# A change to a kernel

A Trainium2 kernel in raw Bass. Each change is traced through the code before it is run; then its result is given, and at the end why.

## The inputs

From the reference program:

~~~python
D_MODEL = 1024
BATCH = 1
SEQ = 256
DEPTH = 1
HEAD_DIM = 64
HEADS_DIFF = 4
HEADS_MOBA = 8
N_HEADS_TOTAL = HEADS_DIFF + HEADS_MOBA
DIFF_WIDTH = HEADS_DIFF * 2 * HEAD_DIM
MOBA_WIDTH = HEADS_MOBA * HEAD_DIM
MIX_WIDTH = DIFF_WIDTH + MOBA_WIDTH
IN_PROJ_WIDTH = 3 * MIX_WIDTH
DIFF_Q_BLOCK = 128
MOBA_BLOCK = 256
MOBA_TOPK = 3
MOBA_Q_CHUNK = 16
NUM_BUCKETS = 32
MAX_DISTANCE = 2048
N_GROUPS = 4
EXPERTS_PER_GROUP = 8
N_EXPERTS = N_GROUPS * EXPERTS_PER_GROUP
EXPERTS_PER_TOKEN = 2
EXPERT_HIDDEN = 256
DISPATCH_CHUNK = 256
RMS_EPS = 1e-6
NEG_INF = -1e30
DEPTH_2 = 2
N_A = DEPTH_2 // 2
N_B = DEPTH_2 - N_A
EXPAND = 2
D_INNER = EXPAND * D_MODEL
SSM_HEAD_DIM = 64
SSM_HEADS = D_INNER // SSM_HEAD_DIM
HEADS_PER_GROUP = SSM_HEADS // N_GROUPS
D_STATE = 128
CONV_K = 4
CONV_DIM = D_INNER + 2 * N_GROUPS * D_STATE
IN_PROJ_DIM = 2 * D_INNER + 2 * N_GROUPS * D_STATE + SSM_HEADS
CHUNK = 128
DT_MIN = 0.001
DT_MAX = 0.1
SB_HEAD_DIM = 64
SB_BLOCK = 128
def setup_inputs(seed=0):
    out = dict(first_inputs(seed))
    for name, value in second_inputs(seed + 1).items():
        if name != "x":
            out[name + "_2"] = value
    return out
def setup_inputs(seed=0):
    import zlib
    import numpy as np
    out = dict(_drawn_inputs(seed))
    spreads = {}
    factors = {'lambda_q1': 8.0,
     'moba_q_g': 3.306,
     'moba_k_g': 3.092,
     'm_conv_b_2': 6.623,
     'm_D_2': 2.779,
     'kv_norm_2': 4.254,
     'k_norm_2': 8.0,
     's_norm_2': 4.474,
     'q_norm_2': 8.0,
     'ple_norm_2': 6.426}
    for name, (base, spread) in spreads.items():
        noise = np.random.default_rng([zlib.crc32(name.encode()), seed]).standard_normal(out[name].shape)
        drawn = base * np.exp(spread * noise) if base else spread * noise
        out[name] = __import__('jax').numpy.asarray(drawn.astype(out[name].dtype))
    for name, factor in factors.items():
        out[name] = (out[name] * factor).astype(out[name].dtype)
    return out
~~~

## The kernel

This version passes the check below. Parts that the changes do not touch are left out, as marked.

~~~python
import math
from contextlib import ExitStack
import numpy as np
import concourse.bass as bass
from concourse import mybir
F32 = mybir.dt.float32
R32 = mybir.dt.float32r
I32 = mybir.dt.int32
ALU = mybir.AluOpType
ACT = mybir.ActivationFunctionType
AX = mybir.AxisListType
P = 128
D = 1024
S = 256
TT = S // P
KT = D // P
HD = 64
DIFF_HEADS, MOBA_HEADS = 4, 8
UNITS = DIFF_HEADS + MOBA_HEADS
MAPS = 2 * DIFF_HEADS + MOBA_HEADS
BUCKETS, MAX_DISTANCE = 32, 2048
EXPERTS, GROUPS, PER_GROUP, HIDDEN = 32, 4, 8, 256
SLOTS = 32
QUAD = 4
QUADS = EXPERTS // QUAD
D_INNER, SSM_HEADS, CONV_K = 2048, 32, 4
CONV_TILES = 24
SB_HEADS = 16
# ... lines 29 to 31 left out
RING = 12
UNIT = 2048
UNITS_A = 16
# ... lines 35 to 37 left out
HT_HI_SLOT = 3
ARENA = 19776
# ... lines 40 to 52 left out
def constants():
    a, b = np.arange(P)[:, None], np.arange(P)[None, :]
    parts = {
        "ident": a == b, "tri_le": a <= b, "tri_lt": a < b, "flip": a + b == P - 1,
# ... lines 57 to 70 left out
def two_blocks(nc, d, out):
# ... lines 72 to 74 left out
    with ctx:
        def sb(name, shape, dt=F32):
            return ctx.enter_context(nc.sbuf_tensor(name, shape, dt))
# ... lines 78 to 80 left out
        sb("slab", [P, 16 + RING * UNIT + ARENA + KT * S])
# ... lines 82 to 84 left out
        ring, ring_r = twin("ring", [P, RING, UNIT], 0)
        arena, arena_r = twin("arena", [P, ARENA], RING * UNIT)
        hT, hT_lo = twin("hT", [P, KT, S], RING * UNIT + ARENA)
        hT_hi = ring_r[:, HT_HI_SLOT, :].rearrange("p (a b) -> p a b", a=KT)
# ... lines 89 to 95 stand in the diff
        ga = sb("ga", [P, KT])
        headp = sb("headp", [P, 3, SSM_HEADS])
        nlam = sb("nlam", [P, 1])
        ss = sb("ss", [P, 6, 2, TT])
        rs = sb("rs", [P, 6, TT])
        pbuf = sb("pbuf", [P, TT, 256])
        counts_i = sb("counts_i", [P, 2], I32)
        banks = [ctx.enter_context(nc.psum_tensor(f"bank{i}", [P, 512], F32)) for i in range(8)]
# ... lines 104 to 106 left out
        class Arena:
# ... lines 108 to 111 left out
            def twin(self, *dims):
# ... lines 113 to 115 left out
                return [self.view(a[:, self.at - n:self.at], dims) for a in (arena, arena_r)]
# ... lines 117 to 123 left out
        def over(ap, *dims):
            n = ap.shape[1]
            return ap.unsqueeze(2).to_broadcast([P, n, dims[0]])
        def repeat(ap, n):
            return ap.unsqueeze(1).to_broadcast([P, n, ap.shape[1]])
        def cols(ap, n):
# ... lines 130 to 136 stand in the diff
        v_a = A(TT, D)
        qT_a, kT_a = A(KT, S), A(KT, S)
        hank, hank_lo = A.twin(UNITS, 256)
        _, hank_hi = A.twin(UNITS, 256)
# ... lines 141 to 144 left out
        ssd, rsd = A(UNITS, TT), A(UNITS, TT)
        hss, hrs = A(TT, 8), A(TT, 8)
        lamv = A(4, 64)
        lame = A(2)
# ... lines 149 to 154 stand in the diff
        xg = M(KT, P)
        selwT_q = M(S)
        hpre = M(2, 512)
        sg = M(QUAD, 64)
        hid = M(QUAD, 64)
        dn = M(D)
        rl = M(TT, 36)
        gmx, gex, gsum, gidx = M(TT), M(TT, GROUPS), M(TT), M(TT)
        geq, gc = M(TT, GROUPS), M(TT, GROUPS)
# ... lines 164 to 169 left out
        extra = [arena[:, ARENA - (i + 1) * UNIT:ARENA - i * UNIT] for i in range(EXTRA - 1)]
        extra.append(hT.rearrange("p a b -> p (a b)"))
        B = Arena()
        xc, xc_r = B.twin(CONV_TILES, S)
# ... lines 174 to 181 left out
        dta, dtu, dtw, dtl, dtq, dtv = (cols(seg[:, 0, 64 * i:64 * i + 64], TT) for i in range(6))
# ... lines 183 to 205 left out
        wr = sb("wr", [P, KT, 36])
        wdt = sb("wdt", [P, KT, SSM_HEADS])
        bias_dram = nc.dram_tensor("bias_rows", (UNITS, 384), F32, kind="Internal").ap()
        hi_a, lo_a, hi_w, lo_w, hi_turned, lo_turned, turned2, hi_turned2, lo_turned2, yT_hi_ready, yT_lo_ready, tap_ready = map(
            sem, ("hi_a", "lo_a", "hi_w", "lo_w", "hi_turned", "lo_turned", "turned2", "hi_turned2", "lo_turned2",
                  "yT_hi_ready", "yT_lo_ready", "tap_ready"))
        hank_hi_ready, hank_lo_ready = map(sem, ("hank_hi_ready", "hank_lo_ready"))
        x_loaded, const_loaded, rows_loaded, small_loaded, lam_loaded = map(sem, (
# ... lines 214 to 219 left out
        used_a, used_e, used_b = map(sem, ("used_a", "used_e", "used_b"))
        act_step, dve_step, pool_step = map(sem, ("act_step", "dve_step", "pool_step"))
        gains_ps, gains_ready, lam_sum, lam_exp = map(sem, (
            "gains_ps", "gains_ready", "lam_sum", "lam_exp"))
        ss_ready, hn_ready, turn_ps, turned, x_ready = map(sem, (
# ... lines 225 to 229 left out
        router_ps, exp_in, exp_out, msel_ready, rank_ps, npass_ready = map(
            sem, ("router_ps", "exp_in", "exp_out", "msel_ready", "rank_ps", "npass_ready"))
# ... lines 232 to 280 left out
        assert len(units_a) == UNITS_A and len(units_b) == UNITS_B
# ... lines 282 to 285 left out
        def e_slot(j):
            return (UNITS_A + j) % RING
        def e_full(slot):
            return 16 * (1 + sum(a_slot(n) == slot for n in range(UNITS_A)))
        def e_view(j, odd):
            return extra[j] if odd and j < EXTRA else ring[:, e_slot(j), :]
        def a_slot(n):
            return 4 + (n % SHORT - UNITS_A % SHORT) % SHORT
        def b_slot(n):
            return (UNITS_A + n % SHORT) % RING
        def b_full(n):
            return full_b[n % SHORT], 16 * (n // SHORT + 1)
        SPLIT = [n for n in range(UNITS_B) if n not in (AT_PLE0 + 1, AT_PLE1 + 1)]
        H_KV, H_MOUT = SPLIT.index(AT_KV), SPLIT.index(AT_MOUT)
        H_PLE0, H_SOUT, H_PLE1 = SPLIT.index(AT_PLE0), SPLIT.index(AT_SOUT), SPLIT.index(AT_PLE1)
        class WeightsA:
            split, slot, used, hi_ready, lo_ready = range(UNITS_A), a_slot, used_a, hi_a, lo_a
            def full(n):
                return full_a[a_slot(n)], 16 * (n // SHORT + 1)
        class WeightsB:
            split, slot, used, hi_ready, lo_ready, full = SPLIT, b_slot, used_b, hi_w, lo_w, b_full
        def w_hi(h):
            return ring_r[:, HI_SLOTS[h % 4], :]
        def maps_of(u):
            return [2 * u, 2 * u + 1] if u < DIFF_HEADS else [u + DIFF_HEADS]
# ... lines 311 to 317 stand in the diff
        @block.sync
        def _(sp):
            xin = d["x"][0].rearrange("(t p) n -> t p n", p=P)
            for t in range(TT):
                sp.dma_start(x[:, t, :], xin[t]).then_inc(x_loaded, 16)
            sp.dma_start(cols(ring[:, a_slot(0), :], 4), units_a[0]).then_inc(full_a[a_slot(0)], 16)
            sp.dma_start(consts[:, :], d["consts"]).then_inc(const_loaded, 16)
            for name, n in (("dq", "diff_q_g"), ("dk", "diff_k_g"), ("mq", "moba_q_g"), ("mk", "moba_k_g"),
                            ("sq", "q_norm_2"), ("sk", "k_norm_2")):
                at = GAIN[name]
                sp.dma_start(cols(rows_a[at:at + 1, :], 2), bass.AP(d[n].tensor, 0, [[HD, 1], [0, 2], [1, HD]]))\
                  .then_inc(rows_loaded, 16)
            sp.dma_start(rows_a[GAIN["sub"]:GAIN["sub"] + 1, :], d["diff_sub_g"]).then_inc(rows_loaded, 16)
            for n in range(1, UNITS_A):
                if n == 2:
                    sp.dma_start(tab[0:BUCKETS, :], d["rel_bias"]).then_inc(tab_loaded, 16)
                    sp.dma_start(onehot[0:BUCKETS + 1, :], d["onehot"]).then_inc(tab_loaded, 16)
                    for i, m in enumerate(("lambda_q1", "lambda_k1", "lambda_q2", "lambda_k2")):
                        sp.dma_start(lamv[:, i, :], d[m].to_broadcast([P, HD])).then_inc(lam_loaded, 16)
                    sp.wait_ge(rows_loaded, 16 * ROW_LOADS)
                if n == 6:
                    sp.dma_start(pbuf[:, :, :], d["p_2"][0, 0].rearrange("(t p) n -> p t n", p=P)).then_inc(p_loaded, 16)
                    for i, m in enumerate(("m_dt_bias_2", "m_A_log_2", "m_D_2")):
# ... lines 341 to 351 stand in the diff
                if n == 8:
                    sp.wait_ge(u_ready, 1)
                    sp.dma_start(bias_dram, u_sb[0:UNITS, :]).then_inc(bias_moved, 16)
                if n == 10:
                    sp.wait_ge(bias_moved, 16)
                    sp.dma_start(hank, bass.AP(bias_dram.tensor, 0, [[1, P], [384, UNITS], [1, 256]]))\
                      .then_inc(bias_moved, 16)
                if n >= SHORT:
                    sp.wait_ge(used_a, n - SHORT + 1)
                sp.dma_start(cols(ring[:, a_slot(n), :], 4), units_a[n]).then_inc(full_a[a_slot(n)], 16)
            for j, (v, e) in enumerate(QUAD_UNITS):
                sp.wait_ge(used_a, UNITS_A - SHORT + j + 1 if j < SHORT else min(UNITS_A, UNITS_A - 4 + j - SHORT + 1))
                sp.dma_start(ring[:, e_slot(j), :], v[e]).then_inc(full_a[e_slot(j)], 16)
            for j, (v, e) in enumerate(QUAD_UNITS):
# ... lines 366 to 372 stand in the diff
                  .then_inc(full_x[j] if j < EXTRA else full_a[e_slot(j)], 16)
            sp.wait_ge(npass_ready, 1)
            npass = sp.value_load(counts_i[0:1, 0:1], min_val=1, max_val=S // SLOTS)
            first_free = sp.value_load(counts_i[0:1, 1:2], min_val=QUADS * RING - RING + 1,
                                       max_val=S // SLOTS * QUADS * RING)
            with sp.Fori(1, npass * (QUADS // 2)) as pair:
                for odd in range(2):
                    for j, (v, e) in enumerate(QUAD_UNITS):
                        ago = 2 if j < EXTRA else 1
                        sp.wait_ge(used_e, pair * (2 * RING) + ((odd - ago) * RING + j + 1))
                        src = v[bass.ds((pair % (QUADS // 2)) * (2 * QUAD) + (odd * QUAD + e), 1)]
                        sp.dma_start(e_view(j, odd), src.rearrange("e p n -> (e p) n"))\
                          .then_inc(full_x[j] if odd and j < EXTRA else full_a[e_slot(j)], 16)
            for n in range(UNITS_B):
                if n < SHORT:
                    sp.wait_ge(used_e, first_free + n)
                else:
                    sp.wait_ge(used_b, n - SHORT + 1)
                dst = cols(ring[:, b_slot(n), :], 2 if n in (AT_PLE0 + 1, AT_PLE1 + 1) else 4)
                sp.dma_start(dst, units_b[n]).then_inc(full_b[n % SHORT], 16)
            sp.wait_ge(x_ready, 24)
            sp.dma_start(out[0].rearrange("(t p) n -> p t n", p=P), x[:, :, :]).then_inc(out_stored, 16)
            sp.wait_ge(out_stored, 16)
        @block.scalar
        def _(act):
            chain = [0]
            def link(ins):
                chain[0] += 1
# ... lines 401 to 407 stand in the diff
               .then_inc(rows_loaded, 16)
            act.dma_start(rows_c[0:96, :], d["m_conv_w_2"].rearrange("o j (k p) -> (o j k) p", p=P))\
               .then_inc(rows_loaded, 16)
            def squares(i, halves=(0, 1)):
                for half in halves:
                    for t in range(TT):
                        if i == 0:
                            act.wait_ge(x_loaded, 16 * TT)
                        else:
                            act.wait_ge(x_ready, 4 * i - 4 + 2 * half + t + 1)
                        at = (slice(None), t, slice(512 * half, 512 * half + 512))
                        act.activation(hn[at], x[at], ACT.Square, accum_out=ss[:, i, half, t:t + 1])\
                           .then_inc(ss_ready, 1)
            def hi(*hs, of=WeightsB):
                for h in hs:
                    act.wait_ge(*of.full(of.split[h]))
                    if h >= 4:
                        act.wait_ge(of.used, of.split[h - 4] + 1)
                    act.activation(w_hi(h), ring[:, of.slot(of.split[h]), :], ACT.Copy).then_inc(of.hi_ready, 1)
            def turned_hi(i, halves=(0, 1)):
                for n in range(2 * halves[0], 2 * halves[-1] + 2):
                    half, t = n // 2, n % 2
                    at = (slice(None), slice(4 * half, 4 * half + 4), slice(P * t, P * t + P))
                    act.wait_ge(turned, 4 * i + n + 1)
                    act.activation(hT_hi[at], hT[at], ACT.Copy).then_inc(hi_turned, 1)
            hi(0, of=WeightsA)
            squares(0)
            turned_hi(0)
            hi(1, of=WeightsA)
            act.wait_ge(lam_sum, 1)
            act.activation(lame[:, :], lame[:, :], ACT.Exp).then_inc(lam_exp, 1)
            hi(2, 3, of=WeightsA)
            def project(kinds, used, at, c_act, c_dve, t_ps, t_ready, sq, v, gate, turned_to, i, h0=0,
                        of=WeightsB):
                j = 0
                n_v = n_g = 0
                act.wait_ge(rs_ready, i + 1)
                pend = None
                def copy_turned(jj, dst, gain):
                    for t in range(TT):
                        act.wait_ge(t_ps, 2 * jj + t + 1)
                        src, to = cols(banks[4 + t][:, :], 4), dst[:, :, P * t:P * t + P]
                        if gain is None:
                            act.activation(to, src, ACT.Copy).then_inc(t_ready, 1)
                        else:
                            act.activation(to, src, ACT.Identity, scale=gain).then_inc(t_ready, 1)
                for c, kind in enumerate(kinds):
                    hi(h0 + 2 * c + 4, of=of)
                    act.wait_ge(used, at + 2 * c + 2)
                    for t in range(TT):
                        bank = banks[2 * (c % 2) + t]
                        if kind == "qk":
                            if j >= 1 and t == 0:
                                act.wait_ge(c_dve, 2 * j)
                            act.activation(sq[:, t, :], bank[:, :], ACT.Square, scale=rs[:, i, t:t + 1])\
                               .then_inc(c_act, 1)
                        elif kind == "v":
                            act.activation(v[:, t, 512 * n_v:512 * n_v + 512], bank[:, :], ACT.Identity,
                                           scale=rs[:, i, t:t + 1]).then_inc(c_act, 1)
                        else:
                            act.activation(gate[:, t, 512 * n_g:512 * n_g + 512], bank[:, :], ACT.Silu,
                                           scale=rs[:, i, t:t + 1])\
# ... lines 470 to 475 left out
                    hi(h0 + 2 * c + 5, of=of)
# ... lines 477 to 623 left out
            def embed(i):
                act.wait_ge(pT_ps, i + 1)
                act.activation(pT, cols(banks[6][:, :], 2), ACT.Copy).then_inc(pT_ready, 1)
            def sigmoids(i, at, c):
                act.wait_ge(rs_ready, 4 + 2 * i)
                act.wait_ge(used_b, at + 3 + 2 * c)
                for t in range(TT):
                    if c == 1:
                        act.wait_ge(x_ready, 12 + 8 * i + t + 1)
                    act.activation(sig[:, t, :], banks[2 * c + t][:, :], ACT.Sigmoid,
                                   scale=rs[:, 3 + 2 * i, t:t + 1]).then_inc(sig_ready, 1)
# ... lines 635 to 652 left out
            for n in range(4):
                half, t = n // 2, n % 2
# ... lines 655 to 691 left out
        def _(pool):
# ... lines 693 to 699 left out
            def link(ins):
                chain[0] += 1
                ins.then_inc(pool_step, 1)
                pool.wait_ge(pool_step, chain[0])
            def rsqrt(dst, src, eps, ready, step, done):
                pool.wait_ge(ready, step)
                link(pool.tensor_scalar(dst, src, eps, None, ALU.add))
                pool.tensor_tensor(dst, dst, C("neghalf")[:, 0:src.shape[1]], ALU.pow).then_inc(done, 1)
            def norm(i):
# ... lines 709 to 711 left out
                pool.tensor_tensor(rs[:, i, :], rs[:, i, :], C("neghalf")[:, 0:TT], ALU.pow).then_inc(rs_ready, 1)
                pool.wait_ge(rs_ready, i + 1)
            def project(i, hs, hr, hsum, hroot):
                for j in range(4):
                    for t in range(TT):
# ... lines 717 to 720 left out
                        pool.tensor_scalar(v, v, rs[:, i, t:t + 1], None, ALU.mult).then_inc(hroot, 1)
# ... lines 722 to 728 left out
            for k in range(8):
# ... lines 730 to 732 left out
                if k == 0:
                    pool.wait_ge(small_loaded, 16 * SMALL_LOADS)
                    pool.wait_ge(cb_ready, 2)
                    pool.wait_ge(decay_ready, 1)
                if c == 0:
# ... lines 738 to 740 left out
                    pool.tensor_tensor(cols(xdte, 8), cols(xdt[:, k % 2, :], 8),
                                       over(toend[:, 8 * g:8 * g + 8], HD), ALU.mult).then_inc(xdte_ready, 1)
                for b in range(2):
                    pool.wait_ge(dec_ready, 2 * k + b + 1)
                    v = cols(seg[:, k % 2, 512 * b:512 * b + 512], 4)
                    pool.tensor_tensor(v, v, repeat(cb[:, c, P * g:P * g + P], 4), ALU.mult).then_inc(m_ready, 1)
                pool.tensor_tensor(cols(y, 8), cols(y, 8), over(headp[:, 2, 8 * g:8 * g + 8], HD), ALU.mult)\
# ... lines 748 to 759 left out
        def _(dve):
            chain = [0]
            def link(ins):
                chain[0] += 1
# ... lines 764 to 770 stand in the diff
                for t in range(TT):
                    dve.wait_ge(rs_ready, i + 1)
                    src, dst = x[:, t, :], hn[:, t, :]
                    if permuted:
                        src, dst = src.rearrange("p (j k) -> p k j", k=KT), cols(dst, KT)
                    dve.tensor_scalar(dst, src, rs[:, i, t:t + 1], None, ALU.mult)\
                       .then_inc(hn_ready, 1)
            def lo(*hs, of=WeightsB):
                for h in hs:
                    slot = of.slot(of.split[h])
                    dve.wait_ge(of.hi_ready, h + 1)
                    dve.tensor_tensor(ring_r[:, slot, :], ring[:, slot, :], w_hi(h).bitcast(F32), ALU.subtract)\
                       .then_inc(of.lo_ready, 1)
            def part(n):
                return slice(None), slice(4 * (n // 2), 4 * (n // 2) + 4), slice(P * (n % 2), P * (n % 2) + P)
            def low(i, n):
# ... lines 787 to 798 stand in the diff
                        low(i, n)
                if second is not None:
                    for n in range(2 * halves[0], 2 * halves[-1] + 2):
                        half = n // 2
                        dve.tensor_tensor(hT2[part(n)], cols(banks[bank0 + n % 2][:, :], 4),
                                          over(second[:, 4 * half:4 * half + 4], P), ALU.mult).then_inc(turned2, 1)
            def G(name, n=KT):
                return gcol[:, GAIN[name]:GAIN[name] + n]
            dve.wait_ge(gains_ready, 2)
            lo(0, of=WeightsA)
            turn(0, G("norm1"), split=True)
            lo(1, of=WeightsA)
            for i, a in enumerate(("dq", "mq", "sq")):
                at = GAIN[a]
                link(dve.tensor_scalar(gq[:, i:i + 1], gcol[:, at:at + 1], gcol[:, at + 1:at + 2], 8.0,
                                       ALU.mult, ALU.mult))
            link(dve.memset(ga[:, :], 1.0))
            dve.tensor_scalar(ga[:, 0:4], G("sub", 1).to_broadcast([P, 4]), 1.0 - LAMBDA_INIT, None, ALU.mult)\
               .then_inc(gains_ready, 1)
            dve.wait_ge(gains_ready, 3)
            dve.wait_ge(lam_loaded, 16 * 4)
            for i in range(2):
                link(dve.tensor_tensor(lamv[:, 2 * i, :], lamv[:, 2 * i, :], lamv[:, 2 * i + 1, :], ALU.mult))
                ins = dve.tensor_reduce(lame[:, i:i + 1], lamv[:, 2 * i, :], AX.X, ALU.add)
                if i == 0:
                    link(ins)
            ins.then_inc(lam_sum, 1)
            dve.wait_ge(lam_exp, 1)
            link(dve.tensor_scalar(nlam[:, :], lame[:, 1:2], lame[:, 0:1], -LAMBDA_INIT, ALU.subtract, ALU.add))
            dve.wait_ge(u_ps, 1)
            dve.tensor_copy(u_sb[0:UNITS, :], banks[7][0:UNITS, 0:384]).then_inc(u_ready, 1)
            lo(2, 3, of=WeightsA)
            def project(kinds, c_act, c_dve, t_ps, sq, qk, hs, hr, hsum, hroot, h0=0, of=WeightsB):
                j = 0
                for c, kind in enumerate(kinds):
                    lo(*([h0 + 2 * c + 3] if c else []), h0 + 2 * c + 4, of=of)
                    if of is WeightsA and c == 2:
                        dve.wait_ge(hank_hi_ready, 1)
# ... lines 837 to 841 left out
                    for t in range(TT):
                        dve.wait_ge(c_act, 2 * c + t + 1)
                        dve.tensor_reduce(hs[:, t, :], cols(sq[:, t, :], 8), AX.X, ALU.add).then_inc(hsum, 1)
                    for t in range(TT):
                        dve.wait_ge(hroot, 2 * j + t + 1)
                        dve.tensor_tensor(cols(qk[:, j % 2, t, :], 8), cols(banks[2 * (c % 2) + t][:, :], 8),
                                          over(hr[:, t, :], HD), ALU.mult).then_inc(c_dve, 1)
                    j += 1
                lo(h0 + 2 * len(kinds) + 3, of=of)
            project(["qk", "qk", "v", "qk", "qk", "v"], proj_act, proj_dve, qkT_ps,
                    sq_a, qk_a, hss, hrs, hss_ready, hrs_ready, of=WeightsA)
# ... lines 853 to 859 left out
            def combine(u):
# ... lines 861 to 876 left out
                for t, (lo, hi) in enumerate(parts):
                    pa = probs[:, a % 4, lo:hi]
                    ins = dve.scalar_tensor_tensor(pa, pa, prec[:, a, t:t + 1], probs[:, b % 4, lo:hi],
# ... lines 880 to 897 left out
            for u in range(UNITS + 2):
                if u + 1 < UNITS:
                    maxima(u + 1)
                if u < UNITS:
# ... lines 902 to 904 left out
            turn(1, ga, split=True, bank0=3)
            def add_product(c, bank0, used, at):
                dve.wait_ge(used, at)
                for t in range(TT):
                    xv = x[:, t, 512 * c:512 * c + 512]
# ... lines 910 to 920 stand in the diff
            link(dve.tensor_tensor(geq, gl, over(gmx, 4), ALU.is_equal))
            dve.tensor_tensor(gex, gl, over(gmx, 4), ALU.subtract).then_inc(exp_in, 1)
            link(dve.tensor_tensor(gc, geq, repeat(C("iota_low")[:, 0:4], TT), ALU.mult))
            link(dve.tensor_reduce(gidx, gc, AX.X, ALU.min))
            link(dve.tensor_tensor(geq, repeat(C("iota_low")[:, 0:4], TT), over(gidx, 4), ALU.is_equal))
            link(dve.tensor_scalar(gc, geq, -NEG, NEG, ALU.mult, ALU.add))
            for t in range(TT):
                ins = dve.tensor_tensor(cols(el[:, t, :], GROUPS), cols(rl[:, t, GROUPS:36], GROUPS),
                                        over(gc[:, t, :], PER_GROUP), ALU.add)
            link(ins)
            def pick(vals, mx, oh):
                link(dve.tensor_reduce(mx, vals, AX.X, ALU.max))
                link(dve.tensor_tensor(eq, vals, over(mx, EXPERTS), ALU.is_equal))
                link(dve.tensor_tensor(cand, eq, repeat(C("iota_low"), TT), ALU.mult))
                link(dve.tensor_reduce(i1, cand, AX.X, ALU.min))
                link(dve.tensor_tensor(oh, repeat(C("iota_low"), TT), over(i1, EXPERTS), ALU.is_equal))
# ... lines 937 to 949 left out
            link(dve.tensor_tensor(oh1, oh1, over(w1, EXPERTS), ALU.mult))
            link(dve.tensor_tensor(oh2, oh2, over(w2, EXPERTS), ALU.mult))
# ... lines 952 to 966 left out
            with dve.Fori(0, npass) as r:
# ... lines 968 to 975 left out
                with dve.Fori(0, QUADS) as g:
                    q = r * QUADS + g
                    for b in range(2):
                        dve.wait_ge(gather_ps, q * 2 + (b + 1))
                        dve.tensor_tensor(xg[:, 4 * b:4 * b + 4, :], cols(banks[4 + b][:, :], 4),
                                          over(g2[:, 4 * b:4 * b + 4], P), ALU.mult).then_inc(xg_ready, 1)
# ... lines 982 to 994 left out
            for half in range(2):
                for t in range(TT):
                    dve.tensor_copy(x[:, t, 512 * half:512 * half + 512], banks[2 * t + half][:, :])\
                       .then_inc(x_ready, 1)
            dve.wait_ge(x_ready, 8)
# ... lines 1000 to 1004 left out
            def turned_y(j):
                c, g = j // 4, j % 4
                dve.wait_ge(yT_ps, j + 1)
                dve.tensor_tensor(yT[:, 4 * g:4 * g + 4, P * c:P * c + P], cols(banks[6 + j % 2][:, :], 4),
                                  over(gcol[:, 48 + 4 * g:52 + 4 * g], P), ALU.mult).then_inc(yT_ready, 1)
# ... lines 1010 to 1036 left out
            def conv(ci):
                dve.wait_ge(tap_ready, ci + 1)
                c = XBC_ORDER[ci]
                for tap in range(CONV_K - 2, -1, -1):
                    lag = CONV_K - 1 - tap
                    for k in range(4):
                        tile = 4 * c + k
                        src = banks[2 * (ci % 2) + k // 2][:, 256 * (k % 2):256 * (k % 2) + 256 - lag]
# ... lines 1045 to 1071 left out
            for k in range(8):
# ... lines 1073 to 1079 left out
                dve.tensor_tensor(cols(xdt[:, k % 2, :], 8), cols(banks[k % 2][:, :], 8),
                                  over(dtb[:, c, 8 * g:8 * g + 8], HD), ALU.mult).then_inc(xdt_ready, 1)
# ... lines 1082 to 1106 left out
            def gated(i, c):
                for t in range(TT):
# ... lines 1109 to 1111 left out
                    dve.tensor_tensor(xv, xv, pret[:, t, :], ALU.add).then_inc(x_ready, 1)
# ... lines 1113 to 1124 left out
            for n in range(4):
                half, t = n // 2, n % 2
# ... lines 1127 to 1182 left out
        def _(pe):
            ident = C("ident")
            def turn(i, wait, src=hn, bank0=6, halves=(0, 1)):
                for n in range(2 * halves[0], 2 * halves[-1] + 2):
                    half, t = n // 2, n % 2
                    pe.wait_ge(*wait(n))
                    if n >= 2 or i >= 1:
                        pe.wait_ge(turned, 4 * i + n - 1)
                    if i == 5 and n >= 2:
                        pe.wait_ge(turned2, n - 1)
                    for k in range(4):
                        kt = 4 * half + k
                        ins = pe.transpose(banks[bank0 + n % 2][:, P * k:P * k + P],
                                           src[:, t, P * kt:P * kt + P], ident)
                    ins.then_inc(turn_ps, 1)
            def product(hi, low, bank0, u0, n_units, ready=None, n_kt=None, kt0=0, of=WeightsB,
                        middle=None):
                n_kt = n_kt or 4 * n_units
                for i in range(n_units):
                    h = of.split.index(u0 + i)
                    pe.wait_ge(of.lo_ready, h + 1)
                    if ready is not None:
                        pe.wait_ge(ready[0], ready[1] + 2 * i + 2)
                    wh, wl = cols(w_hi(h), 4), cols(ring_r[:, of.slot(u0 + i), :], 4)
                    for t in range(TT):
                        if t == 1 and middle is not None:
                            middle()
                        for k in range(4):
                            kt = kt0 + 4 * i + k
                            a, b = hi[:, kt, P * t:P * t + P], low[:, kt, P * t:P * t + P]
                            pe.matmul(banks[bank0 + t][:, :], a, wh[:, k, :], start=kt == 0, stop=False)
                            pe.matmul(banks[bank0 + t][:, :], a, wl[:, k, :], start=False, stop=False)
                            ins = pe.matmul(banks[bank0 + t][:, :], b, wh[:, k, :], start=False,
                                            stop=kt == n_kt - 1)
# ... lines 1217 to 1223 stand in the diff
                pe.wait_ge(tab_loaded, 32)
                pe.wait_ge(ones_set, 1)
                pe.wait_ge(turned, 4)
                pe.matmul(banks[7][0:UNITS, 0:384], tab[0:BUCKETS + 1, :], onehot[0:BUCKETS + 1, :],
                          start=True, stop=True).then_inc(u_ps, 1)
            def project(kinds, multiply, c_act, c_dve, t_ps, t_ready, qk):
# ... lines 1230 to 1232 left out
                def turn_qk(jj):
                    for t in range(TT):
# ... lines 1235 to 1237 left out
                        for p in range(4):
                            ins = pe.transpose(banks[4 + t][:, P * p:P * p + P], qk[:, jj % 2, t, P * p:P * p + P],
                                               ident)
                        ins.then_inc(t_ps, 1)
                for c, kind in enumerate(kinds):
# ... lines 1243 to 1252 left out
                        j += 1
                if pend is not None:
                    turn_qk(pend)
            def multiply_a(c, bank0):
# ... lines 1257 to 1266 stand in the diff
            pe.wait_ge(proj_act, 12)
            pe.wait_ge(proj_dve, 8)
            pe.wait_ge(qkT_ready, 8)
            def logits(u):
                for m in maps_of(u):
                    if m >= 4:
                        pe.wait_ge(probs_ready, m - 3)
                    r0, pair, bank = HD * (m % 2), m // 2, banks[LOGIT_BANKS[m % 4]]
                    for t, lo, hi in ((0, 0, 128), (1, 128, 384)):
                        n = hi - lo
                        pe.matmul(bank[:, lo:hi], qT_a[r0:r0 + HD, pair, P * t:P * t + P],
                                  kT_a[r0:r0 + HD, pair, 0:n], start=True, stop=False)
                        pe.matmul(bank[:, lo:hi], flip_r, hank_hi[:, u, 256 - n:256], start=False, stop=False)
                        ins = pe.matmul(bank[:, lo:hi], flip_r, hank_lo[:, u, 256 - n:256], start=False, stop=True)
                    ins.then_inc(logits_ps, 1)
# ... lines 1282 to 1287 stand in the diff
                    if u >= 2:
                        pe.wait_ge(wT_ready, u - 1)
                    m, bank = maps_of(u)[0], banks[3 + u % 2]
# ... lines 1291 to 1298 stand in the diff
                    if v >= 2:
                        pe.wait_ge(y_ready, v - 1)
                    bank, w = banks[5 + v % 2], wT[:, v % 2, :]
# ... lines 1302 to 1304 left out
                    pe.matmul(bank[:, 128:128 + n], w[:, 256:384], v_a[:, 1, at:at + n], start=False, stop=True)\
                      .then_inc(pv_ps, 1)
            turn(1, lambda n: (y_ready, DIFF_HEADS), bank0=3, halves=(0,))
# ... lines 1308 to 1327 stand in the diff
            pe.matmul(b[:, 32:64], C("ones"), msel[:, 0, :], start=True, stop=False)
# ... lines 1329 to 1334 stand in the diff
            pe.sem_inc(scatter_ps, 1)
            pe.sem_inc(selT_ps, 1)
            with pe.Fori(0, npass) as r:
                with pe.Fori(0, QUADS // 2) as pair_i:
                    pair = r * (QUADS // 2) + pair_i
                    for odd in range(2):
# ... lines 1341 to 1343 left out
                        for b in range(2):
                            for k in range(4):
                                kt = 4 * b + k
                                for t in range(TT):
                                    ins = pe.matmul(banks[4 + b][:, P * k:P * k + P], hn[:, t, P * kt:P * kt + P],
# ... lines 1349 to 1407 left out
                        for half in range(2):
                            pe.wait_ge((dn0_ready, dn1_ready)[half], q + 2)
# ... lines 1410 to 1415 left out
            pe.wait_ge(lo_turned, 12)
# ... lines 1417 to 1493 left out
            for k in range(8):
                if k + 1 < 8:
                    step_in(k + 1)
                if k < 6:
                    c, half = 1 + k // 2, k % 2
# ... lines 1499 to 1517 left out
            for g in range(4):
                product(yT_hi, yT_lo, 0, AT_MOUT + g, 1, ready=(yT_lo_ready, 3 + g), n_kt=16, kt0=4 * g,
                        middle=(lambda: turn_y(6 + g)) if g < 2 else None)
# ... lines 1521 to 1527 left out
            def embedding(i, at, x_from):
                base = 12 + 12 * i
                product(hT_hi, hT_lo, 0, at, 1, ready=(lo_turned, base), n_kt=KT,
                        middle=lambda: turn(4 + 3 * i, lambda n: (x_ready, x_from + n + 1), src=x, halves=(1,)))
                pe.wait_ge(*b_full(at + 1))
                w = cols(ring[:, b_slot(at + 1), :], 2)
                for c in range(2):
                    if c == 1:
                        pe.wait_ge(turned, 20 + 12 * i)
# ... lines 1537 to 1552 left out
            def multiply(c, bank0):
                if c == 0:
                    product(hT_hi, hT_lo, bank0, AT_KV, 1, ready=(lo_turned, 16), n_kt=KT,
                            middle=lambda: turn(5, lambda n: (x_ready, 12 + n + 1), src=x, bank0=4, halves=(1,)))
# ... lines 1557 to 1601 left out
            product(hT_hi, hT_lo, 0, AT_SOUT, 1, ready=(lo_turned, 20), n_kt=KT,
                    middle=lambda: turn(6, lambda n: (o_ready, SB_HEADS), halves=(1,)))
            product(hT_hi, hT_lo, 0, AT_SOUT + 1, 1, ready=(lo_turned, 22), n_kt=KT, kt0=4)
            pe.wait_ge(turned, 28)
# ... lines 1606 to 1630 left out
~~~

## The check

Each version is built for the chip and then run in the instruction-level simulator with its race detector on. The run must end, and the outputs must be finite and agree with the reference within bounds. A version can fail by a data race, a semaphore race, a deadlock, NaN or inf, wrong values, a read of memory that it has not written, or a refusal by the build. The simulator fills memory that was never written with NaN and refuses most reads of bytes that still belong to an earlier tile. The race detector takes semaphore waits and drains, with what follows from them, as order. Queue order serves between TensorE's matmuls and transposes, except in the row-tile case below; on another engine it does not order a compute instruction's write after an earlier compute instruction's read, whatever the distance. It also counts as data races, when nothing orders them, two engines on one PSUM bank and 32-partition quadrant, reads included; two matmuls from different row tiles of one tiling mode into one bank and quadrant; and two Pool instructions in which different Q7 cores both read or both write the same 16 partitions, the cores being counted from each operand's start partition. A wait on an engine's compute instruction covers its earlier compute instructions. Most reads of SBUF or PSUM bytes last written under another tensor's name are refused, padding included.

## Change 1, to the kernel above

~~~diff
--- before.py
+++ after.py
@@ -89,7 +89,7 @@
         consts = sb("consts", [P, n_const])
         x = sb("x_residual", [P, TT, D])
         hn = sb("hn", [P, TT, D])
-        gcol = sb("gcol", [P, 96])
+        gcol = sb("gcol", [P, 104])
         ccol = sb("ccol", [P, 96])
         g2 = sb("g2", [P, KT])
         gq = sb("gq", [P, 3])
@@ -130,7 +130,7 @@
             return ap.rearrange("p (a b) -> p a b", a=n)
         GAIN = {"norm1": 0, "m_norm": 8, "kv": 16, "s_norm": 24, "ple0": 32, "ple1": 40,
                 "ynorm": 48, "conv_b": 64, "dq": 88, "dk": 89, "mq": 90, "mk": 91, "sq": 92,
-                "sk": 93, "sub": 94}
+                "sk": 93, "sub": 94, "norm2": 95}
         A = Arena()
         qk_a = A(2, TT, 512)
         sq_a = A(TT, 512)
@@ -149,6 +149,7 @@
         rows_a, rows_c = A(P), A(P)
         u_sb, tab, onehot = A(384), A(UNITS), A(384)
         y_a = hn
+        xT = arena[:, 0:KT * S].rearrange("p (a b) -> p a b", a=KT)
         M = Arena()
         sel = M(TT, EXPERTS * SLOTS)
         selw_q = M(TT, P)
@@ -311,7 +312,7 @@
         def unit_of(m):
             return m // 2 if m < 2 * DIFF_HEADS else m - DIFF_HEADS
         SMALL_LOADS = 10
-        ROW_LOADS = 15
+        ROW_LOADS = 16
         SPLIT_TURNS = [0, 1, 3, 4, 5, 6, 7]
         LOGIT_BANKS = [0, 1, 2, 7]
         block = ctx.enter_context(nc.Block())
@@ -341,11 +342,11 @@
                         sp.dma_start(headp[:, i, :], d[m].to_broadcast([P, SSM_HEADS])).then_inc(small_loaded, 16)
                     sp.dma_start(g2[:, :], d["norm2_g"].rearrange("o (p k) -> (o p) k", k=KT))\
                       .then_inc(small_loaded, 16)
-                    sp.dma_start(wr[:, :, 0:GROUPS], d["router_group"][0].rearrange("(p k) n -> p k n", k=KT))\
+                    sp.dma_start(wr[:, :, 0:GROUPS], d["router_group"][0].rearrange("(k p) n -> p k n", p=P))\
                       .then_inc(small_loaded, 16)
                     for g in range(GROUPS):
                         sp.dma_start(wr[:, :, GROUPS + PER_GROUP * g:GROUPS + PER_GROUP * (g + 1)],
-                                     d["router_expert"][0, g].rearrange("(p k) n -> p k n", k=KT))\
+                                     d["router_expert"][0, g].rearrange("(k p) n -> p k n", p=P))\
                           .then_inc(small_loaded, 16)
                     sp.dma_start(wdt[:, :, :], d["m_in_2"][0][:, 5120:5152].rearrange("(k p) n -> p k n", p=P))\
                       .then_inc(small_loaded, 16)
@@ -366,7 +367,7 @@
                 if j == 0:
                     sp.wait_ge(x_ready, 2)
                 if j == EXTRA - 1:
-                    sp.wait_ge(router_ps, 1)
+                    sp.wait_ge(used_a, UNITS_A)
                 if j >= EXTRA:
                     sp.wait_ge(used_e, j + 1)
                 sp.dma_start(e_view(j, 1), v[QUAD + e])\
@@ -401,7 +402,8 @@
                 ins.then_inc(act_step, 1)
                 act.wait_ge(act_step, chain[0])
             for name, n in (("norm1", "norm1_g"), ("m_norm", "m_norm_2"), ("s_norm", "s_norm_2"),
-                            ("ynorm", "m_ynorm_2"), ("conv_b", "m_conv_b_2"), ("ple0", "ple_norm_2")):
+                            ("ynorm", "m_ynorm_2"), ("conv_b", "m_conv_b_2"), ("ple0", "ple_norm_2"),
+                            ("norm2", "norm2_g")):
                 v = d[n].rearrange("o (k p) -> (o k) p", p=P)
                 act.dma_start(rows_a[GAIN[name]:GAIN[name] + v.shape[0], :], v).then_inc(rows_loaded, 16)
             act.dma_start(rows_a[GAIN["kv"]:GAIN["kv"] + KT, :], d["kv_norm_2"].rearrange("(k p) -> k p", p=P))\
@@ -764,7 +766,7 @@
                 ins.then_inc(dve_step, 1)
                 dve.wait_ge(dve_step, chain[0])
             dve.memset(tab[BUCKETS:BUCKETS + 1, :], 1.0).then_inc(ones_set, 1)
-            for i, (dst, n) in enumerate(((gcol, 95), (ccol, 96))):
+            for i, (dst, n) in enumerate(((gcol, 103), (ccol, 96))):
                 dve.wait_ge(gains_ps, i + 1)
                 dve.tensor_copy(dst[:, 0:n], banks[4 + i][:, 0:n]).then_inc(gains_ready, 1)
             def norm(i, permuted=False):
@@ -787,12 +789,12 @@
                 dve.wait_ge(hi_turned, 4 * SPLIT_TURNS.index(i) + n + 1)
                 dve.tensor_tensor(hT_lo[part(n)], hT[part(n)], hT_hi[part(n)].bitcast(F32), ALU.subtract)\
                    .then_inc(lo_turned, 1)
-            def turn(i, gain, second=None, split=False, bank0=6, halves=(0, 1)):
+            def turn(i, gain, second=None, split=False, bank0=6, halves=(0, 1), dst=hT):
                 for n in range(2 * halves[0], 2 * halves[-1] + 2):
                     half = n // 2
                     dve.wait_ge(turn_ps, 4 * i + n + 1)
                     src = cols(banks[bank0 + n % 2][:, :], 4)
-                    dve.tensor_tensor(hT[part(n)], src, over(gain[:, 4 * half:4 * half + 4], P), ALU.mult)\
+                    dve.tensor_tensor(dst[part(n)], src, over(gain[:, 4 * half:4 * half + 4], P), ALU.mult)\
                        .then_inc(turned, 1)
                     if split and n % 2:
                         low(i, n - 1)
@@ -910,11 +912,12 @@
                     dve.tensor_tensor(xv, banks[bank0 + t][:, :], xv, ALU.add).then_inc(x_ready, 1)
             for c in range(2):
                 add_product(c, 2 * c, used_a, 12 + 2 * c + 2)
-            dve.wait_ge(x_ready, 4)
+                turn(2, G("norm2"), halves=(c,), dst=xT)
             norm(1, permuted=True)
-            turn(2, g2)
             dve.wait_ge(router_ps, 1)
-            link(dve.tensor_copy(rl, cols(banks[4][:, 0:72], 2)))
+            for t in range(TT):
+                ins = dve.tensor_scalar(rl[:, t, :], banks[4 + t][:, 0:36], rs[:, 1, t:t + 1], None, ALU.mult)
+            link(ins)
             iota32 = C("iota")
             gl = rl[:, :, 0:GROUPS]
             link(dve.tensor_reduce(gmx, gl, AX.X, ALU.max))
@@ -1217,7 +1220,7 @@
                     ins.then_inc(of.used, 1)
             pe.wait_ge(const_loaded, 16)
             pe.wait_ge(rows_loaded, 16 * ROW_LOADS)
-            pe.transpose(banks[4][:, 0:95], rows_a[0:95, :], ident[0:95, 0:95]).then_inc(gains_ps, 1)
+            pe.transpose(banks[4][:, 0:103], rows_a[0:103, :], ident[0:103, 0:103]).then_inc(gains_ps, 1)
             pe.transpose(banks[5][:, 0:96], rows_c[0:96, :], ident[0:96, 0:96]).then_inc(gains_ps, 1)
             turn(0, lambda n: (x_loaded, 16 * TT), src=x, halves=(0,))
             def bias_rows():
@@ -1257,10 +1260,11 @@
                 if c == 0:
                     product(hT_hi, hT_lo, bank0, 0, 1, ready=(lo_turned, 0), n_kt=KT, of=WeightsA,
                             middle=lambda: turn(0, lambda n: (x_loaded, 16 * TT), src=x, halves=(1,)))
-                    product(hT_hi, hT_lo, bank0, 1, 1, ready=(lo_turned, 2), n_kt=KT, kt0=4, of=WeightsA,
-                            middle=bias_rows)
+                    product(hT_hi, hT_lo, bank0, 1, 1, ready=(lo_turned, 2), n_kt=KT, kt0=4, of=WeightsA)
                 else:
                     product(hT_hi, hT_lo, bank0, 2 * c, 2, of=WeightsA)
+                if c == 1:
+                    bias_rows()
             project(["qk", "qk", "v", "qk", "qk", "v"], multiply_a,
                     proj_act, proj_dve, qkT_ps, qkT_ready, qk_a)
             pe.wait_ge(hank_lo_ready, 1)
@@ -1282,6 +1286,8 @@
             logits(0)
             logits(1)
             for u in range(UNITS + 1):
+                if u + 2 < UNITS:
+                    logits(u + 2)
                 if u < UNITS:
                     pe.wait_ge(w_ready, u + 1)
                     pe.wait_ge(probs_ready, maps_of(u)[0] + 1)
@@ -1291,8 +1297,6 @@
                     for i in range(3):
                         ins = pe.transpose(bank[:, P * i:P * i + P], probs[:, m % 4, P * i:P * i + P], ident)
                     ins.then_inc(wT_ps, 1)
-                if u + 2 < UNITS:
-                    logits(u + 2)
                 if u >= 1:
                     v = u - 1
                     pe.wait_ge(wT_ready, v + 1)
@@ -1308,20 +1312,23 @@
             product(hT_hi, hT_lo, 0, 12, 1, ready=(lo_turned, 4), n_kt=KT, of=WeightsA,
                     middle=lambda: turn(1, lambda n: (y_ready, UNITS), bank0=3, halves=(1,)))
             product(hT_hi, hT_lo, 0, 13, 1, ready=(lo_turned, 6), n_kt=KT, kt0=4, of=WeightsA)
-            product(hT_hi, hT_lo, 2, 14, 2, of=WeightsA)
-            pe.wait_ge(x_ready, 4)
+            product(hT_hi, hT_lo, 2, 14, 1, n_kt=KT, of=WeightsA)
+            turn(2, lambda n: (x_ready, n + 1), src=x, halves=(0,))
+            product(hT_hi, hT_lo, 2, 15, 1, n_kt=KT, kt0=4, of=WeightsA)
+            pe.wait_ge(small_loaded, 16 * SMALL_LOADS)
+            for half in range(2):
+                if half == 1:
+                    turn(2, lambda n: (x_ready, n + 1), src=x, halves=(1,))
+                pe.wait_ge(turned, 10 + 2 * half)
+                for t in range(TT):
+                    for kt in range(4 * half, 4 * half + 4):
+                        ins = pe.matmul(banks[4 + t][:, 0:36], xT[:, kt, P * t:P * t + P], wr[:, kt, :],
+                                        start=kt == 0, stop=kt == KT - 1)
+            ins.then_inc(router_ps, 1)
             for t in range(TT):
                 for half in range(2):
                     pe.matmul(banks[2 * t + half][:, :], ident, x[:, t, 512 * half:512 * half + 512],
                               start=True, stop=True)
-            turn(2, lambda n: (hn_ready, n % 2 + 1))
-            pe.wait_ge(turned, 12)
-            pe.wait_ge(small_loaded, 16 * SMALL_LOADS)
-            for t in range(TT):
-                for kt in range(KT):
-                    ins = pe.matmul(banks[4][:, 36 * t:36 * t + 36], hT[:, kt, P * t:P * t + P], wr[:, kt, :],
-                                    start=kt == 0, stop=kt == KT - 1)
-            ins.then_inc(router_ps, 1)
             pe.wait_ge(msel_ready, 1)
             b = banks[5]
             pe.matmul(b[:, 0:32], C("tri_lt"), msel[:, 0, :], start=True, stop=True)
@@ -1329,6 +1336,7 @@
             pe.matmul(b[:, 32:64], C("tri_lt"), msel[:, 1, :], start=False, stop=True)
             pe.matmul(b[:, 64:96], C("ones"), msel[:, 0, :], start=True, stop=False)
             pe.matmul(b[:, 64:96], C("ones"), msel[:, 1, :], start=False, stop=True).then_inc(rank_ps, 1)
+            pe.wait_ge(hn_ready, 2)
             pe.wait_ge(npass_ready, 1)
             npass = pe.value_load(counts_i[0:1, 0:1], min_val=1, max_val=S // SLOTS)
             pe.sem_inc(fold_ps, 4)
~~~

### Trace

1. Hunks in the diff's order.
 - `gcol` grows from 96 to 104 columns.
 - `GAIN` gains `"norm2": 95`.
 - `xT` views `arena[:, 0:2048]` as [P, 8, 256].
 - `ROW_LOADS` goes from 15 to 16.
 - The `wr` loads change from `(p k)` to `(k p)`.
 - The extra load `j == EXTRA - 1` waits on `used_a` 16 instead of `router_ps`.
 - ACT loads `norm2_g` into `rows_a` rows 95..102.
 - The DVE gain copy widens to 103 columns.
 - DVE `turn` gains `dst`.
 - DVE runs `turn(2)` by halves after each `add_product`. `wait_ge(x_ready, 4)` goes, and `rl` is scaled out of banks 4 and 5.
 - The PE gains transpose widens to 103.
 - `bias_rows` (bank 7, `u_ps`) moves from the middle of A unit 1 to after the `c == 1` product.
 - `logits(u + 2)` moves earlier within the attention loop.
 - The PE tail has units 14 and 15 split, `turn(2)` reading `x`, router matmuls in banks 4 and 5, the identity matmuls later, and a new `hn_ready` wait.

2. Gains. SP makes 6 + 1 row loads. ACT makes 7 in its name loop, 1 for `kv` and 1 for `rows_c`. The sum is 16, equal to `ROW_LOADS`. Rows 95..102 are 8 rows after `sub` at 94, so rows 0..102 are all written. `ident[0:103, 0:103]` fits the operand, and `gcol[:, 95:103]` is inside 104 columns. Growth is 32 bytes per partition; the whole total cannot be formed from the printed lines.

3. Router layout. `wr[p, k, n]` now holds row 128k + p. `xT[p, kt, s]` comes from transposing `x[:, t, P * kt:...]` and scaling by `norm2[128kt + p]`, so the contraction matches. The rms factor is applied afterwards by `rs[:, 1, t:t + 1]`, one per token partition of bank 4 + t. Values agree. `g2` and the permuted `hn` stay in the `(p k)` layout for the gather.

4. `xT` bytes. If the left-out `Arena` starts at 0, `qk_a = A(2, TT, 512)` occupies 0..2047 and `sel = M(2, 1024)` the same. The last printed PE reads of `qk_a` are in `turn_qk`, and DVE writes `xT` only after `turn_ps` 9, later on PE. The `sel` writers are in left-out lines. The name is `arena` for writer and reader alike.

5. Does the moved `bias_rows` still meet its consumer in time? The DVE stream is, in order:
 `lo(0, of=WeightsA)`, `turn(0, G("norm1"), split=True)`, `lo(1, of=WeightsA)`, gains, lambda, then
 `dve.wait_ge(u_ps, 1)`, `dve.tensor_copy(u_sb[0:UNITS, :], banks[7]...)`, `lo(2, 3, of=WeightsA)`, `project(...)`.
 None of these lines is in the diff. Each `lo` call adds one to `lo_a` per unit. At the `u_ps` wait, `lo_a` can therefore be at most 2.

6. PE before the change, by hand. For `c == 0`, unit 0 waits `lo_a` 1. Unit 1 waits `lo_a` 2, and in its middle (t == 1) `bias_rows` ran. That raised `u_ps` to 1, and DVE went on to `lo(2, 3)`. PE then took `c == 1` with `lo_a` 3 and 4.

7. PE after the change.
 - For `c == 0`, unit 0 waits `lo_a >= 1`, which is met. Its middle is `turn(0, halves=(1,))`; DVE serves that in `turn(0)`, with `turned` reaching 4.
 - Unit 1 waits `lo_a >= 2`, which `lo(1)` meets, and runs with no middle.
 - For `c == 1`, the `else` branch calls `product(hT_hi, hT_lo, bank0, 2, 2, of=WeightsA)`. Its first unit has h = 2 and executes `pe.wait_ge(of.lo_ready, h + 1)`, that is `lo_a >= 3`.
 - Only after that call does `if c == 1: bias_rows()` run, with `.then_inc(u_ps, 1)`.

8. Can anything else break this circle? The third increment of `lo_a` is in `lo(2, 3)`, behind `dve.wait_ge(u_ps, 1)`. The increment of `u_ps` in print is the matmul in `bias_rows`, behind `lo_a >= 3`. ACT's `hi(2, 3)` raises `hi_a`, not `lo_a`. The lambda exchange completes (`lam_sum`, then `lam_exp`), so DVE does reach the `u_ps` wait. A queue does not pass its own wait. PE waits for DVE and DVE waits for PE, on every schedule.

9. The rest also stops. SP at n == 8 waits `u_ready` 1, which follows the same DVE copy. ACT's projection waits on `used_a` 2c + 2, so it completes c = 0 and stalls at c = 1 with `used_a` at 2.

10. Remaining places.
 - `logits(u + 2)` earlier: at u = 0 it issues map pairs 4 and 5, waiting `probs_ready` 1 and 2. Those concern maps 0 and 1, already issued, so no cycle shows in print. The guards on the `probs` buffers are in left-out ACT and DVE lines.
 - Units 14 and 15: `lo(15)` ends DVE's `project`, so its increment precedes `add_product`. `turn(2)` at n = 0, 1 needs `turned` 7 and 8, given by turns 0 and 1, and `x_ready` 1 and 2, from `add_product(0)` at `used_a` 14. n = 2, 3 need `turned` 9 and 10 and `x_ready` 3 and 4, from `add_product(1)` at `used_a` 16. No cycle there.
 - Banks: the router groups stay in 4 and 5 while transposes use 6 and 7, so no zero region is shared. The Trainium skill, on PSUM, states that a first matmul clears bits over its own bank and quadrants only. The rank matmuls into bank 5 come after `msel_ready`, later than DVE's linked `rl` read.
 - The last extra load overwrites `hT`. `used_a` 16 follows the last `hT_lo` read, and `turn(2)` no longer writes `hT`.
 - The removed `wait_ge(x_ready, 4)` on DVE: `norm(1)` waits `rs_ready` 2, which derives from ACT's squares; those waited on `x_ready` up to 4. The Pool lines between are left out.
 - The gather's `hn` reads are ordered by the new `pe.wait_ge(hn_ready, 2)`.

11. Forecast. The tail rework shows no fault in print. The moved `bias_rows` puts the only printed `u_ps` increment behind `lo_a >= 3`, while DVE puts the third `lo_a` increment behind `u_ps >= 1`. This is met early in the A projection and is certain on every schedule, so the kernel should hang there, before any later hazard.

Verdict before the run: it deadlocks (chance of passing: 3 in 100).

### Result

The version deadlocked.

~~~text
DeadlockException: Deadlock detected!
simulate(): machine quiescent with 65 timeline(s) still parked — deadlock:
  core 0 I-1420: parked on SemWait { wait: SyncWait { sync_type: semaphore, id: 249, ant_name: Some("hss_ready"), wait_mode: sem_ge_imm, wait_value: Some(1), wait_reg: None }, receive_overhead_ns: 35 }
  core 0 I-1710: parked on SemWait { wait: SyncWait { sync_type: semaphore, id: 121, ant_name: Some("u_ps"), wait_mode: sem_ge_imm, wait_value: Some(1), wait_reg: None }, receive_overhead_ns: 7 }
[cut]
~~~

## Trying a fix

Steps 5 to 8 found it: `I-1710`, parked on `u_ps` at 1, is DVE's wait before `lo(2, 3)`, while PE needs `lo_a` 3 before the moved `bias_rows`. `hss_ready` starves downstream; the message is cut. Repair: put `lo(2, 3)` first, leaving `bias_rows` where the change put it.

~~~diff
--- before.py
+++ after.py
@@ -828,7 +828,7 @@
             dve.wait_ge(lam_exp, 1)
             link(dve.tensor_scalar(nlam[:, :], lame[:, 1:2], lame[:, 0:1], -LAMBDA_INIT, ALU.subtract, ALU.add))
+            lo(2, 3, of=WeightsA)
             dve.wait_ge(u_ps, 1)
             dve.tensor_copy(u_sb[0:UNITS, :], banks[7][0:UNITS, 0:384]).then_inc(u_ready, 1)
-            lo(2, 3, of=WeightsA)
             def project(kinds, c_act, c_dve, t_ps, sq, qk, hs, hr, hsum, hroot, h0=0, of=WeightsB):
                 j = 0
~~~

`lo(2, 3)` needs only `hi_a` 3 and 4, from ACT's `hi(2, 3)`, whose loads precede SP's `u_ready` wait at n == 8. PE then finishes the `c == 1` product and raises `u_ps`. The order of `lo_a` increments stays. The risk is a left-out wait on DVE ahead of that product, which is unlikely because banks 2 and 3 are fresh, or a fault in the reworked tail that the hang hid. Neither shows in print. Chance of passing: 82 in 100.

The patched version passed the check.

The run confirms that the deadlock is gone and that no hidden fault stopped it; the patched version was not run on a chip. The patch cures the cycle and keeps `bias_rows` after the `c == 1` product. It gives up the `u_sb` copy's place ahead of `lo(2, 3)`. Calling `bias_rows` after the `c == 0` products would also break the cycle, but takes back part of the move.

## Why change 1 failed

The rule comes from the code: an engine's queue does not pass its own wait, so a signal must not stand behind work that its waiter still has to release. Before change 1, `middle=bias_rows` in unit 1 needed only `lo_a` 2, which `lo(1, of=WeightsA)` raises ahead of that wait.

A chip would hang too (not run): the Trainium skill on debugging hangs lists unsatisfiable semaphore waits as a cause.

The trace in hindsight. The forecast before the first run was right. Steps 5 to 8 decided it.

Step 9 is false in its cause: "waits on `used_a` 2c + 2, so it completes c = 0 and stalls at c = 1". At c = 1, ACT first runs `hi(h0 + 2 * c + 4, of=of)`, that is `hi(6)`, which needs `used_a` 3, so it would park before the `used_a` 4 wait. "Completes c = 0" also rests on left-out lines.

Step 10 misnames "map pairs 4 and 5": `maps_of(2)` gives maps 4 and 5, and `m // 2` puts both in pair 2. Its `probs_ready` counts hold.

No second fault was named. The patched version leaves the tail, `xT`, the earlier `logits` and the `hn_ready` wait alone, so step 10's doubts ran clean in the simulator.

To carry over. When an instruction that signals another engine is moved behind a wait, check that nothing this wait needs, directly or through other engines, stands behind a wait for that same signal.
